# A change to a kernel

A Trainium2 kernel in Tile for eight cores. Each change is traced through the code before it is run; then its result is given, and at the end why.

## The inputs

From the reference program:

~~~python
D_MODEL = 1024
BATCH = 1
SEQ = 512
DEPTH = 1
SB_HEADS = 8
SB_HEAD_DIM = 64
SB_WIDTH = SB_HEADS * SB_HEAD_DIM
SB_BLOCK = 128
POOL_WINDOWS = (2, 4, 8, 16)
POOL_GROUPS = 4
POOL_GROUP_DIM = 64
POOL_WIDTH = POOL_GROUPS * POOL_GROUP_DIM
GM_GROUPS = 4
GM_GROUP_DIM = 64
GM_WIDTH = GM_GROUPS * GM_GROUP_DIM
GM_CHUNK = 128
N_BRANCH = 3
D_FF = 4 * D_MODEL
RMS_EPS = 1e-6
IN_SIZES = (SB_WIDTH, SB_WIDTH, SB_WIDTH, POOL_WIDTH, GM_WIDTH, GM_WIDTH, N_BRANCH * D_MODEL)
D_IN = sum(IN_SIZES)
IN_SPLITS = tuple(int(s) for s in np.cumsum(IN_SIZES)[:-1])
kernel_name = "hybrid_stickbreak_pool_gmlp_block"
_drawn_inputs = setup_float32
def setup_float32(seed: int = 0) -> dict:
    key = jax.random.key(0)
    ks = jax.random.split(key, 18)
    def nrm(k, shape, scale):
        return jax.random.normal(k, shape, jnp.float32) * scale
    def gain(k, shape):
        return 1.0 + 0.05 * jax.random.normal(k, shape, jnp.float32)
    return {
        "x": nrm(ks[0], (BATCH, SEQ, D_MODEL), 1.0),
        "w_in": nrm(ks[1], (DEPTH, D_MODEL, D_IN), D_MODEL ** -0.5),
        "w_pool": nrm(ks[2], (DEPTH, POOL_GROUPS, POOL_GROUP_DIM, POOL_GROUP_DIM), POOL_GROUP_DIM ** -0.5),
        "pool_scale": gain(ks[3], (DEPTH, POOL_WIDTH)),
        "gm_gain": gain(ks[4], (DEPTH, GM_WIDTH)),
        "w_spatial": nrm(ks[5], (DEPTH, GM_GROUPS, GM_CHUNK, GM_CHUNK), GM_CHUNK ** -0.5),
        "b_spatial": gain(ks[6], (DEPTH, GM_GROUPS, GM_CHUNK)),
        "w_br_sb": nrm(ks[7], (DEPTH, SB_WIDTH, D_MODEL), SB_WIDTH ** -0.5),
        "w_br_pool": nrm(ks[8], (DEPTH, POOL_WIDTH, D_MODEL), POOL_WIDTH ** -0.5),
        "w_br_gm": nrm(ks[9], (DEPTH, GM_WIDTH, D_MODEL), GM_WIDTH ** -0.5),
        "w_out": nrm(ks[10], (DEPTH, D_MODEL, D_MODEL), D_MODEL ** -0.5),
        "g_mix_pre": gain(ks[11], (DEPTH, D_MODEL)),
        "g_mix_post": gain(ks[12], (DEPTH, D_MODEL)),
        "g_ff_pre": gain(ks[13], (DEPTH, D_MODEL)),
        "g_ff_post": gain(ks[14], (DEPTH, D_MODEL)),
        "w_ff_in": nrm(ks[15], (DEPTH, D_MODEL, D_FF), D_MODEL ** -0.5),
        "w_ff_out": nrm(ks[16], (DEPTH, D_FF, D_MODEL), D_FF ** -0.5),
    }
def setup_float32(seed=0):
    import zlib
    import numpy as np
    out = dict(_drawn_inputs(seed))
    spreads = {}
    factors = {'gm_gain': 4.758, 'b_spatial': 3.078}
    for name, (base, spread) in spreads.items():
        noise = np.random.default_rng([zlib.crc32(name.encode()), seed]).standard_normal(out[name].shape)
        drawn = base * np.exp(spread * noise) if base else spread * noise
        out[name] = __import__('jax').numpy.asarray(drawn.astype(out[name].dtype))
    for name, factor in factors.items():
        out[name] = (out[name] * factor).astype(out[name].dtype)
    return out
def setup_inputs():
    return {k: jnp.asarray(v).astype(jnp.bfloat16) for k, v in setup_float32(0).items()}
~~~

## The kernel

This version passes the check below.

~~~python
import numpy as np
import ml_dtypes
from concourse import mybir, bass
from concourse import replica_groups as rg
BF = mybir.dt.bfloat16
F32 = mybir.dt.float32
AF = mybir.ActivationFunctionType
OP = mybir.AluOpType
ET = mybir.EngineType
GROUPS = [list(range(8))]
EPS = 1e-6
S8 = ("core_a", "core_b", "hbm")
LNSET = "natural_log_exp_and_others"
GESET = "gelu_apprx_tanh_and_others"
def input_shard_spec():
    return {
        "x": (None, S8, None),
        "w_spatial": (None, None, "hbm", None),
        "b_spatial": (None, None, "hbm"),
        "w_br_sb": (None, None, S8),
        "w_br_pool": (None, None, S8),
        "w_br_gm": (None, None, S8),
        "w_out": (None, S8, None),
        "w_ff_in": (None, None, S8),
        "w_ff_out": (None, S8, None),
    }
def pool_bands():
    b = np.zeros((2, 80, 4, 64), np.float32)
    for v in range(2):
        for g in range(4):
            w = 2 ** (g + 1)
            for t in range(64):
                n = min(t + 1, w) if v == 0 else w
                b[v, t + 17 - w:t + 17, g, t] = 1.0 / n
                b[v, t + 16, g, t] -= 1.0
    return b.astype(ml_dtypes.bfloat16)
def kernel(tc, ins, outs):
    nc = tc.nc
    with tc.sbuf_pool(name="sb", bufs=1) as sb, tc.psum_pool(name="ps", bufs=1) as pp:
        with tc.manual_schedule(engines={ET.PE, ET.Activation, ET.DVE, ET.SP}):
            body(tc, nc, ins, outs[0], sb, pp)
def body(tc, nc, ins, out, sb, pp):
    V, A, G, T, SP = nc.vector, nc.scalar, nc.gpsimd, nc.tensor, nc.sync
    def bank(i, shape, dt=F32):
        return pp.tile(shape, dt, tag=f"b{i}", name=f"b{i}")
    def st(shape, dt, name):
        return sb.tile(shape, dt, name=name)
    def mm(out, lhsT, rhs, start, stop):
        return T.matmul(out, lhsT, rhs, start=start, stop=stop, skip_group_check=True)
    def after(load, dep):
        tc.add_manual_dep(load.ins, dep.ins.name, mybir.DependencyInfo(mybir.DependencyClass.Sync, mybir.DependencyReason.DATA), reason="order")
    def gather(dst, src, pat, stream, **kw):
        with tc.collective(replica_groups=GROUPS, shared_outs=[dst], sems=1, stream=stream) as cc:
            inc = cc.remote_dma_broadcast_einops(dst, src, remote_sem=cc.sems[0], **pat, **kw)
            cc.wait_inc(cc.sems[0], inc, acquire=[dst])
        return cc.last_trigger
    gr1 = st([8, 128], BF, "gr1")
    A.dma_start(out=gr1[:], in_=ins["g_mix_pre"][0].rearrange("(k p) -> k p", p=128))
    A.preload_act_table_set(LNSET)
    xs = st([64, 1024], BF, "xs")
    SP.dma_start(out=xs[:], in_=ins["x"][0])
    wr = ins["w_in"][0].rearrange("(k p) n -> p k n", p=128)
    wqk = st([128, 8, 128], BF, "wqk")
    wv = st([128, 8, 64], BF, "wv")
    wuv = st([128, 8, 512], BF, "wuv")
    SP.dma_start(out=wuv[:, 0:4], in_=wr[:, 0:4, 1792:2304])
    SP.dma_start(out=wuv[:, 4:8], in_=wr[:, 4:8, 1792:2304])
    pid = nc.partition_id()
    SP.dma_start(out=wqk[:, :, 0:64], in_=wr[:, :, bass.ds(pid * 64, 64)])
    SP.dma_start(out=wqk[:, :, 64:128], in_=wr[:, :, bass.ds(pid * 64 + 512, 64)])
    gr = st([20, 128], BF, "gr")
    for i, nm in enumerate(("g_mix_post", "g_ff_pre")):
        SP.dma_start(out=gr[8 * i:8 * i + 8], in_=ins[nm][0].rearrange("(k p) -> k p", p=128))
    for i, nm in enumerate(("pool_scale", "gm_gain")):
        SP.dma_start(out=gr[16 + 2 * i:18 + 2 * i], in_=ins[nm][0].rearrange("(k p) -> k p", p=128))
    wsp = st([64, 4, 128], BF, "wsp")
    bd = st([128, 2, 128], BF, "bd")
    bb = st([128, 2, 64], BF, "bb")
    ident = st([128, 128], BF, "ident")
    dum = st([128, 512], BF, "dum")
    V.memset(dum[:], 0.0)
    pdum = bank(4, [128, 512])
    def dummies(n, b=None):
        p = pdum if b is None else bank(b, [128, 512])
        for i in range(n):
            mm(p[:], dum[:, 0:128], dum[:], True, True)
    G.memset(ident[:], 0.0)
    G.affine_select(out=ident[:], in_=ident[:], compare_op=OP.not_equal, fill=1.0, base=0, pattern=[[-1, 128]], channel_multiplier=1)
    epst = st([128, 1], F32, "epst")
    V.memset(epst[:], 4 * EPS)
    negm = st([128, 128], BF, "negm")
    G.memset(negm[:], 0.0)
    G.affine_select(out=negm[:], in_=negm[:], compare_op=OP.is_gt, fill=-1e30, base=0, pattern=[[1, 128]], channel_multiplier=-1)
    negu = st([128, 128], BF, "negu")
    G.memset(negu[:], -1.0)
    G.affine_select(out=negu[:], in_=negu[:], compare_op=OP.is_ge, fill=0.0, base=0, pattern=[[-1, 128]], channel_multiplier=1)
    causal = st([64, 192], BF, "causal")
    G.memset(causal[:], 1.0)
    G.affine_select(out=causal[:], in_=causal[:], compare_op=OP.is_ge, fill=0.0, base=-64, pattern=[[1, 192]], channel_multiplier=-1)
    nones = st([128, 128], BF, "nones")
    V.memset(nones[:], -1.0)
    ones = st([128, 128], BF, "ones")
    V.memset(ones[:], 1.0)
    hT = st([128, 8, 528], BF, "hT")
    V.memset(hT[:, :, 0:16], 0.0)
    qT = st([128, 512], BF, "qT")
    kT = st([128, 512], BF, "kT")
    vz = st([128, 4, 128], BF, "vz")
    V.memset(qT[64:128], 0.0)
    V.memset(kT[64:128], 0.0)
    V.memset(bd[:], 0.0)
    V.memset(vz[:], 0.0)
    ss2 = st([64, 2], F32, "ss2")
    scr = st([64, 1024], BF, "scr")
    A.activation(scr[:, 0:512], xs[:, 0:512], AF.Square, accum_out=ss2[:, 0:1])
    V.scalar_tensor_tensor(out=scr[:, 512:1024], in0=xs[:, 512:1024], scalar=1.0, in1=xs[:, 512:1024], op0=OP.mult, op1=OP.mult, accum_out=ss2[:, 1:2])
    pg1 = bank(1, [128, 8], BF)
    dummies(3)
    T.transpose(pg1[:], gr1[:], ident[0:8, 0:8])
    g1 = st([128, 8], F32, "g1")
    ssx = st([64, 1], F32, "ssx")
    V.tensor_tensor(ssx[:], ss2[:, 0:1], ss2[:, 1:2], OP.add)
    eps1 = st([64, 1], F32, "eps1")
    V.memset(eps1[:], EPS)
    rsx = st([64, 1], F32, "rsx")
    A.activation(rsx[:], ssx[:], AF.Ln, bias=eps1[:], scale=1.0 / 1024)
    A.activation(rsx[:], rsx[:], AF.Exp, scale=-0.5)
    A.preload_act_table_set(GESET)
    pw = bank(6, [64, 2, 4, 64], BF)
    V.tensor_copy(g1[:], pg1[:])
    dg = st([64, 64], BF, "dg")
    V.tensor_scalar(out=dg[:], in0=ident[0:64, 0:64], scalar1=rsx[:], scalar2=None, op0=OP.mult)
    px = bank(0, [128, 8, 64])
    for k in range(8):
        mm(px[:, k], xs[:, 128 * k:128 * k + 128], dg[:], True, True)
    dummies(1)
    hsr = st([128, 8, 64], BF, "hsr")
    for c in range(2):
        s = slice(4 * c, 4 * c + 4)
        ev1 = V.tensor_tensor(hsr[:, s], px[:, s], g1[:, s].unsqueeze(2).to_broadcast([128, 4, 64]), OP.mult)
        trig = gather(hT[:, s, 16:528], hsr[:, s], dict(repeat="R p k f -> S p k (R f)"), f"h{c}")
    ev = st([128, 2, 8, 256], BF, "ev")
    V.memset(ev[:], 0.0)
    wp = st([128, 8, 256], BF, "wp")
    after(SP.dma_start(out=wv[:], in_=wr[:, :, bass.ds(pid * 64 + 1024, 64)]), ev1)
    SP.dma_start(out=wsp[:], in_=ins["w_spatial"][0].rearrange("g t p -> t g p"))
    SP.dma_start(out=wp[:], in_=wr[:, :, 1536:1792])
    for h in range(2):
        SP.dma_start(out=bb[64 * h:64 * h + 64],
                     in_=ins["b_spatial"][0].rearrange("(t h) s -> h t s", h=2)[h].partition_broadcast(64))
        SP.dma_start(out=bd[64 * h:64 * h + 64, :, 64 * h:64 * h + 64],
                     in_=ins["w_pool"][0].rearrange("(t h) c d -> h c t d", h=2)[h])
    pband = st([80, 4, 64], BF, "pband")
    bands = nc.inline_tensor(pool_bands())
    SP.dma_start(out=pband[:], in_=bands[bass.ds((pid + 7) // 8, 1)].rearrange("v s g t -> s (v g) t"))
    wg = st([128, 3, 8, 128], BF, "wg")
    hp = st([128, 8, 80], BF, "hp")
    with tc.issue_after(trig.ins):
        G.tensor_copy(hp[:, :, 16:80], hsr[:])
    puv = bank(2, [128, 128 + 256])
    pu, pvv = puv[:, 0:128], puv[0:64, 128:384]
    mm(pu[:, 0:64], wuv[:, 0, 0:128], hsr[:, 0], True, False)
    for k in range(8):
        mm(pvv, hsr[:, k], wuv[:, k, 256:512], False, k == 7)
    for k in range(8):
        for t in range(2):
            if k or t:
                mm(pu[:, 64 * t:64 * t + 64], wuv[:, k, 128 * t:128 * t + 128], hsr[:, k], False, k == 7)
    pgv = bank(5, [128, 20], BF)
    T.transpose(pgv[:], gr[:], ident[0:20, 0:20])
    pxo = bank(1, [128, 8, 64], BF)
    for k in range(8):
        T.transpose(pxo[:, k], xs[:, 128 * k:128 * k + 128], ident[0:64, 0:64])
    gu = st([128, 128], F32, "gu")
    gvv = st([64, 256], F32, "gvv")
    A.activation(gvv[:], pvv, AF.Gelu_apprx_tanh)
    A.activation(gu[:], pu, AF.Gelu_apprx_tanh)
    A.preload_act_table_set(LNSET)
    sv = st([64, 1], F32, "sv")
    scv = st([64, 256], F32, "scv")
    V.scalar_tensor_tensor(out=scv[:], in0=gvv[:], scalar=1.0, in1=gvv[:], op0=OP.mult, op1=OP.mult, accum_out=sv[:])
    rsv = st([64, 1], F32, "rsv")
    A.activation(rsv[:], sv[:], AF.Ln, bias=eps1[:], scale=1.0 / 256)
    A.activation(rsv[:], rsv[:], AF.Exp, scale=-0.5)
    pq = [bank(7, [128, 256]), bank(0, [128, 256])]
    for k in range(8):
        for i in (1, 0):
            mm(pq[i][:], wqk[:, k], hT[:, k, 16 + 256 * i:272 + 256 * i], k == 0, k == 7)
    A.activation(qT[0:64, 256:512], pq[1][0:64], AF.Copy, scale=0.125)
    A.activation(kT[0:64, 256:512], pq[1][64:128], AF.Copy)
    V.tensor_copy(kT[0:64, 0:256], pq[0][64:128])
    kev = V.tensor_scalar(out=qT[0:64, 0:256], in0=pq[0][0:64], scalar1=0.125, scalar2=None, op0=OP.mult)
    vn = st([64, 256], BF, "vn")
    vop = V.tensor_scalar(out=vn[:], in0=gvv[:], scalar1=rsv[:], scalar2=None, op0=OP.mult)
    vall = st([64, 8, 256], BF, "vall")
    gather(vall[:], vn[:], dict(repeat="R p f -> S p R f"), "vn")
    vch = st([64, 2, 256], BF, "vch")
    after(SP.dma_start(out=wg[:, 2], in_=wr[:, :, bass.ds(pid * 128 + 2304 + 2048, 128)]), vop)
    gvec = st([128, 20], F32, "gvec")
    V.tensor_copy(gvec[:], pgv[:])
    gpost, g2, psc, gmgain = gvec[:, 0:8], gvec[:, 8:16], gvec[:, 16:18], gvec[:, 18:20]
    xo = st([128, 8, 64], BF, "xo")
    V.tensor_copy(xo[:], pxo[:])
    gpg2 = st([128, 8], F32, "gpg2")
    V.tensor_tensor(gpg2[:], gpost, g2, OP.mult)
    xg2 = st([128, 8, 64], F32, "xg2")
    G.tensor_tensor(xg2[:], xo[:], g2.unsqueeze(2).to_broadcast([128, 8, 64]), OP.mult)
    G.tensor_copy(vch[:], vall[:, bass.ds((pid // 2) * 2, 2)])
    G.tensor_copy(hp[:, :, 0:16], hT[:, :, bass.ds(pid * 64, 16)])
    units = {0: [(2, 256, 512, 0), (3, 384, 512, 256)],
             1: [(1, 256, 512, 0), (0, 256, 512, 256)],
             2: [(0, 0, 256, 0), (1, 128, 256, 256)]}
    width = {0: 384, 1: 512, 2: 384}
    z = {}
    E = st([128, 3, 512], F32, "E")
    L = st([128, 3, 512], BF, "L")
    at = st([128, 3, 512], BF, "at")
    for b in range(3):
        z[b] = bank(3 + b, [128, width[b]])
        first = True
        for (j, t0, t1, o) in units[b]:
            mm(z[b][:, o:o + t1 - t0], kT[:, 128 * j:128 * j + 128], qT[:, t0:t1], first, False)
            first = False
            if t0 <= 128 * j < t1:
                oo = o + 128 * j - t0
                mm(z[b][:, oo:oo + 128], ident[:], negm[:], False, False)
    def softplus(b):
        w = width[b]
        A.activation(E[:, b, 0:w], z[b][:], AF.Exp)
        A.activation(E[:, b, 0:w], E[:, b, 0:w], AF.Ln, bias=1.0)
        return V.scalar_tensor_tensor(out=L[:, b, 0:w], in0=E[:, b, 0:w], scalar=44.0, in1=z[b][:], op0=OP.min, op1=OP.max)
    def prob(b):
        A.activation(at[:, b, 0:width[b]], z[b][:], AF.Exp)
    wvp = bank(1, [128, 4, 64])
    for n in range(4):
        for k in range(8):
            mm(wvp[:, n], hT[:, k, 16 + 128 * n:144 + 128 * n], wv[:, k], n == 0 and k == 0, k == 7)
    wst = st([64, 2, 4, 64], BF, "wst")
    for m in range(2):
        for g in range(4):
            T.transpose(pw[:, m, g], wsp[:, g, 64 * m:64 * m + 64], ident[0:64, 0:64])
    l0 = softplus(0)
    for m in range(2):
        V.tensor_tensor(wst[:, m], pw[:, m], causal[:, bass.ds((pid % 2) * 64 + 64 - 64 * m, 64)].unsqueeze(1).to_broadcast([64, 4, 64]), OP.mult)
    after(SP.dma_start(out=wg[:, 0], in_=wr[:, :, bass.ds(pid * 128 + 2304, 128)]), kev)
    SP.dma_start(out=wg[:, 1], in_=wr[:, :, bass.ds(pid * 128 + 2304 + 1024, 128)])
    mm(z[0][:, 256:384], negu[:], L[:, 0, 256:384], False, True)
    mm(z[0][:, 128:256], nones[:], L[:, 0, 256:384], False, False)
    mm(z[0][:, 0:256], negu[:], L[:, 0, 0:256], False, True)
    l1 = softplus(1)
    V.tensor_copy(vz[:, :, 0:64], wvp[:])
    prob(0)
    pmx = bank(2, [128, 2, 64])
    for g in range(4):
        q = slice(64 * (g % 2), 64 * (g % 2) + 64)
        for m in range(2):
            mm(pmx[q, g // 2], vch[:, m, 64 * g:64 * g + 64], wst[:, m, g], g < 2 and m == 0, m == 1)
    ppl = bank(0, [80, 256])
    def pproj(k0, k1):
        for k in range(k0, k1):
            mm(ppl[:], hp[:, k], wp[:, k], k == 0, k == 7)
    pproj(0, 5)
    for (o, own) in ((0, False), (256, True)):
        mm(z[1][:, o + 128:o + 256], nones[:], L[:, 0, 256:384], False, False)
        mm(z[1][:, o:o + 256], nones[:], L[:, 0, 0:256], False, False)
        if own:
            mm(z[1][:, o:o + 256], nones[:], L[:, 1, 0:256], False, False)
        mm(z[1][:, o:o + 256], negu[:], L[:, 1, o:o + 256], False, True)
    pproj(5, 8)
    l2 = softplus(2)
    prob(1)
    gm_ = st([128, 2, 64], F32, "gm_")
    gmt = st([128, 2, 64], BF, "gmt")
    V.tensor_tensor(gm_[:], pmx[:], gmgain.unsqueeze(2).to_broadcast([128, 2, 64]), OP.mult)
    V.tensor_tensor(gm_[:], gm_[:], bb[:], OP.add)
    V.tensor_tensor(gmt[:].rearrange("p t f -> p (t f)"), gm_[:].rearrange("p t f -> p (t f)"), gu[:], OP.mult)
    opg = st([128, 4, 512], BF, "opg")
    gather(opg[:, 2:4], gmt[:], dict(repeat="R p t f -> S p t (R f)"), "gm")
    P = st([80, 256], BF, "P")
    pmb = st([128, 2, 64], BF, "pmb")
    mm(z[2][:, 256:384], negu[:], L[:, 2, 256:384], False, True)
    mm(z[2][:, 128:256], nones[:], L[:, 2, 256:384], False, False)
    mm(z[2][:, 0:256], negu[:], L[:, 2, 0:256], False, True)
    prob(2)
    A.preload_act_table_set(GESET)
    def halves(ap):
        return ap.rearrange("p k (r h f) -> p k h r f", h=2, f=32)
    hTv = halves(hT[:, :, 16:528])
    th = st([128, 2, 3, 256], BF, "th")
    sg = st([128, 3, 256], F32, "sg")
    mg = st([128, 2, 3, 256], BF, "mg")
    mT = st([128, 2, 256], BF, "mT")
    pg, br = {}, {}
    def gate(hf, b, bk, ks=(0, 8)):
        if ks[0] == 0:
            pg[hf, b] = bank(bk, [128, 8, 32])
        for k in range(*ks):
            mm(pg[hf, b][:], wg[:, b, k], hTv[:, k, hf], k == 0, k == 7)
        if ks[1] == 8:
            p = pg[hf, b][:].rearrange("p r f -> p (r f)")
            if hf == 0:
                A.activation(th[:, hf, b], p, AF.Tanh, scale=0.5)
            else:
                A.activation(sg[:, b], p, AF.Exp, scale=-1.0)
    def sigmoid(b, part=None):
        if part != 1:
            A.activation(sg[:, b], sg[:, b], AF.Ln, bias=1.0)
        if part != 0:
            A.activation(th[:, 1, b], sg[:, b], AF.Exp, scale=-1.0)
    po = bank(1, [128, 512])
    oT = st([64, 512], BF, "oT")
    osb = st([128, 4, 512], BF, "osb")
    pat_o = dict(repeat="R (p c) f -> S (R p) c f", sizes={"c": 4})
    mm(po[:, 256:512], vz[:, 2], at[:, 0, 0:256], True, False)
    mm(po[:, 384:512], vz[:, 3], at[:, 0, 256:384], False, False)
    mm(po[:, 256:512], vz[:, 1], at[:, 1, 0:256], False, False)
    mm(po[:, 256:512], vz[:, 0], at[:, 1, 256:512], False, True)
    oev0 = V.tensor_copy(oT[:, 256:512], po[0:64, 256:512])
    V.tensor_copy(P[:], ppl[:])
    gather(osb[:, :, 256:512], oT[:, 256:512], pat_o, "oa")
    gate(0, 2, 6, (0, 4))
    mm(po[:, 0:256], vz[:, 0], at[:, 2, 0:256], False, False)
    mm(po[:, 128:256], vz[:, 1], at[:, 2, 256:384], False, True)
    oev = V.tensor_copy(oT[:, 0:256], po[0:64, 0:256])
    gather(osb[:, :, 0:256], oT[:, 0:256], pat_o, "ob")
    pwin = bank(2, [128, 2, 64])
    for g in range(4):
        mm(pwin[64 * (g % 2):64 * (g % 2) + 64, g // 2], P[:, 64 * g:64 * g + 64], pband[:, g], g < 2, True)
    V.tensor_copy(pmb[:], pwin[:])
    gate(0, 2, 6, (4, 8))
    pl = bank(2, [128, 2, 64])
    for t in range(2):
        mm(pl[:, t], bd[:, t], pmb[:, t], t == 0, True)
    plm = st([128, 2, 64], BF, "plm")
    ple = V.tensor_tensor(plm[:], pl[:], psc.unsqueeze(2).to_broadcast([128, 2, 64]), OP.mult)
    gather(opg[:, 0:2], plm[:], dict(repeat="R p t f -> S p t (R f)"), "pl")
    wbs = st([128, 4, 128], BF, "wbs")
    wbp = st([128, 4, 128], BF, "wbp")
    wo = st([128, 1024], BF, "wo")
    gfb = st([128, 256], BF, "gfb")
    SP.dma_start(out=wbp[:, 2:4], in_=ins["w_br_gm"][0].rearrange("(t p) n -> p t n", p=128))
    after(SP.dma_start(out=wbs[:], in_=ins["w_br_sb"][0].rearrange("(P c) n -> P c n", c=4)), oev0)
    after(SP.dma_start(out=wbp[:, 0:2], in_=ins["w_br_pool"][0].rearrange("(t p) n -> p t n", p=128)), oev)
    SP.dma_start(out=wo[:], in_=ins["w_out"][0])
    gfsrc = ins["g_ff_post"][0].rearrange("(q c) -> q c", q=4)
    SP.dma_start(out=gfb[:], in_=gfsrc.partition_broadcast(32))
    w1 = st([128, 8, 512], BF, "w1")
    w2 = st([128, 4, 1024], BF, "w2")
    w1r = ins["w_ff_in"][0].rearrange("(k p) n -> p k n", p=128)
    w2r = ins["w_ff_out"][0].rearrange("(m p) n -> p m n", p=128)
    def load_w1(ks, dep):
        for k in ks:
            ld = SP.dma_start(out=w1[:, 2 * k:2 * k + 2], in_=w1r[:, 2 * k:2 * k + 2])
            if k == ks[0]:
                after(ld, dep)
    def load_w2(ks, dep=None):
        for k in ks:
            ld = SP.dma_start(out=w2[:, k], in_=w2r[:, k])
            if dep is not None and k == ks[0]:
                after(ld, dep)
    load_w1((0, 1), ple)
    quad = st([128, 128], F32, "quad")
    qtab = nc.inline_tensor(np.kron(np.eye(32), np.ones((4, 4))).astype(np.float32))
    SP.dma_start(out=quad[:], in_=qtab[:])
    osv, opv = halves(osb[:]), halves(opg[:])
    def branch(hf, b, bk):
        br[hf, b] = bank(bk, [128, 8, 32])
        nk = 4 if b == 0 else 2
        for k in range(nk):
            lhs = wbs[:, k] if b == 0 else wbp[:, 2 * (b - 1) + k]
            rhs = osv[:, k, hf] if b == 0 else opv[:, 2 * (b - 1) + k, hf]
            mm(br[hf, b][:], lhs, rhs, k == 0, k == nk - 1)
    def gating(hf, b):
        V.scalar_tensor_tensor(out=mg[:, hf, b], in0=th[:, hf, b], scalar=1.0 if hf == 0 else 2.0, in1=br[hf, b][:].rearrange("p r f -> p (r f)"),
                               op0=OP.add if hf == 0 else OP.mult, op1=OP.mult)
    def merge(hf):
        gating(hf, 2)
        gating(hf, 0)
        V.tensor_tensor(mg[:, hf, 2], mg[:, hf, 2], mg[:, hf, 0], OP.add)
        gating(hf, 1)
        V.tensor_tensor(mT[:, hf], mg[:, hf, 1], mg[:, hf, 2], OP.add)
    yo = st([128, 2, 8, 256], BF, "yo")
    ry = st([128, 2, 8, 8, 32], BF, "ry")
    a2a = dict(rearrange="R p n (S f) -> S p R n f")
    sq = st([128, 2, 8, 32], BF, "sq")
    yg = st([128, 2, 8, 32], F32, "yg")
    ygg = st([128, 2, 8, 32], F32, "ygg")
    rs = st([128, 2, 32], F32, "rs")
    hs = st([128, 2, 8, 32], BF, "hs")
    h2 = st([128, 2, 8, 256], BF, "h2")
    py, pss = {}, {}
    def yproj(hf, banks):
        for i in range(4):
            pn = bank(banks[i], [128, 2, 256])
            for n in (2 * i, 2 * i + 1):
                mm(pn[:, n % 2], wo[:, 128 * n:128 * n + 128], mT[:, hf], n % 2 == 0, True)
            ns = slice(2 * i, 2 * i + 2)
            if i % 2 == 0:
                A.activation(yo[:, hf, ns], pn[:], AF.Copy)
            else:
                e = V.tensor_copy(yo[:, hf, ns], pn[:])
            gather(ry[:, hf, :, ns], yo[:, hf, ns], a2a, f"y{hf}{i}")
        return e
    def ysum(hf, i, bk, cs=(0, 1)):
        if cs[0] == 0:
            py[hf, i] = bank(bk, [128, 4, 32])
        for c in cs:
            for r in range(8):
                mm(py[hf, i][:, 2 * c:2 * c + 2], ident[:], ry[:, hf, r, 4 * i + 2 * c:4 * i + 2 * c + 2], c == 0 and r == 0, r == 7)
        if cs[-1] == 0:
            return
        h = slice(4 * i, 4 * i + 4)
        A.activation(sq[:, hf, h], py[hf, i][:], AF.Square)
        V.tensor_tensor(ygg[:, hf, h], py[hf, i][:], gpg2[:, h].unsqueeze(2).to_broadcast([128, 4, 32]), OP.mult)
    def ystat(hf, bk):
        pss[hf] = bank(bk, [128, 32])
        for n in range(8):
            mm(pss[hf][:], ones[:], sq[:, hf, n], n == 0, n == 7)
        A.activation(rs[:, hf], pss[hf][:], AF.Ln, bias=epst[:], scale=1.0 / 1024)
        A.activation(rs[:, hf], rs[:, hf], AF.Exp, scale=-0.5)
    def hidden(hf):
        f = slice(32 * hf, 32 * hf + 32)
        rsb = rs[:, hf].unsqueeze(1).to_broadcast([128, 4, 32])
        hh = [slice(0, 4), slice(4, 8)]
        for s in hh:
            V.tensor_tensor(ygg[:, hf, s], ygg[:, hf, s], rsb, OP.mult)
        for c, s in enumerate(hh):
            V.tensor_tensor(hs[:, hf, s], ygg[:, hf, s], xg2[:, s, f], OP.add)
            gather(h2[:, hf, s], hs[:, hf, s], dict(repeat="R p k f -> S p k (R f)"), f"d{hf}{c}")
    x2 = st([128, 2, 2, 32, 4], BF, "x2")
    x2n = st([128, 2, 256], BF, "x2n")
    s2 = st([128, 2], F32, "s2")
    ev2 = st([128, 2], F32, "ev2")
    v2 = st([128, 2], F32, "v2")
    scr2 = st([128, 256], F32, "scr2")
    def residual(hf):
        f = slice(32 * hf, 32 * hf + 32)
        rsb = rs[:, hf].unsqueeze(1).to_broadcast([128, 8, 32])
        for i in range(2):
            h = slice(4 * i, 4 * i + 4)
            V.tensor_tensor(yg[:, hf, h], py[hf, i][:], gpost[:, h].unsqueeze(2).to_broadcast([128, 4, 32]), OP.mult)
        V.tensor_tensor(yg[:, hf], yg[:, hf], rsb, OP.mult)
        V.tensor_tensor(x2[:, hf].rearrange("p j f q -> p q j f"), yg[:, hf].rearrange("p (q j) f -> p q j f", j=2), xo[:, :, f].rearrange("p (q j) f -> p q j f", j=2), OP.add)
    def xnat(hf, bk):
        px2 = bank(bk, [128, 2, 128], BF)
        for j in range(2):
            T.transpose(px2[:, j], x2[:, hf, j].rearrange("p f q -> p (f q)"), ident[:])
        V.tensor_copy(x2n[:, hf], px2[:].rearrange("p j f -> p (j f)"))
    hid = st([128, 2, 4, 256], BF, "hid")
    rl = st([128, 2, 4, 256], BF, "rl")
    ph = {}
    def ff1(hf, b, hooks=()):
        ph[hf] = [bank(i, [128, 2, 256]) for i in b]
        order = [(k, m) for k in range(4) for m in range(4)] + [(k, m) for mp in range(2) for k in range(4, 8) for m in (2 * mp, 2 * mp + 1)]
        hooks = dict(hooks)
        for i, (k, m) in enumerate(order):
            mm(ph[hf][m // 2][:, m % 2], w1[:, k, 128 * m:128 * m + 128], h2[:, hf, k], k == 0 and m % 2 == 0, k == 7)
            if i + 1 in hooks:
                hooks[i + 1]()
    def relu(hf, i):
        A.activation(rl[:, hf, 2 * i:2 * i + 2], ph[hf][i][:], AF.Relu)
        V.tensor_tensor(hid[:, hf, 2 * i:2 * i + 2], rl[:, hf, 2 * i:2 * i + 2], rl[:, hf, 2 * i:2 * i + 2], OP.mult)
    gate(0, 0, 7)
    branch(0, 2, 3)
    gate(0, 1, 0)
    A.preload_act_table_set(LNSET)
    branch(0, 0, 4)
    branch(0, 1, 5)
    merge(0)
    gate(1, 2, 1, (0, 6))
    dep = yproj(0, (2, 6, 7, 0))
    load_w1((2, 3), dep)
    load_w2((0, 1))
    gate(1, 2, 1, (6, 8))
    sigmoid(2)
    gate(1, 0, 3)
    ysum(0, 0, 4, (0,))
    gate(1, 1, 5, (0, 2))
    ysum(0, 0, 4, (1,))
    gate(1, 1, 5, (2, 4))
    sigmoid(0)
    ysum(0, 1, 2)
    gate(1, 1, 5, (4, 8))
    ystat(0, 0)
    sigmoid(1)
    branch(1, 2, 1)
    branch(1, 0, 7)
    branch(1, 1, 6)
    dummies(4, 0)
    gating(1, 2)
    hidden(0)
    gating(1, 0)
    G.tensor_tensor(mg[:, 1, 2], mg[:, 1, 2], mg[:, 1, 0], OP.add)
    gating(1, 1)
    V.tensor_tensor(mT[:, 1], mg[:, 1, 1], mg[:, 1, 2], OP.add)
    dep = yproj(1, (3, 5, 0, 1))
    load_w2((2, 3), dep)
    residual(0)
    def hook1():
        ysum(1, 0, 3)
        ysum(1, 1, 5)
    ff1(0, (7, 6), ((20, hook1), (24, lambda: relu(0, 0)), (26, lambda: ystat(1, 0))))
    hidden(1)
    relu(0, 1)
    yp0 = st([128, 2, 8, 32, 4], BF, "yp0")
    yp1 = st([128, 2, 2, 8, 16, 4], BF, "yp1")
    rec0 = st([128, 2, 8, 128], BF, "rec0")
    rec1 = st([128, 2, 2, 8, 64], BF, "rec1")
    pf = {}
    sf = st([128, 2, 2], F32, "sf")
    fg = st([128, 2, 2, 128], F32, "fg")
    ff = st([128, 2], F32, "ff")
    e2e = dict(rearrange="R p (S x) -> S p R x")
    def collect(hf, sl):
        own, others = ev[sl, hf, 0], ev[sl, hf, 1:8]
        with tc.collective(replica_groups=GROUPS, shared_outs=[others], sems=1, stream=f"f{hf}{sl.start}") as cc:
            for arm in tc.SwitchCoreId([ET.Pool]):
                rank = arm.logical % 8
                node = arm.node_id_4
                def phys(r):
                    return rg.logical_to_physical_core_id(arm.logical - rank + r, node)
                if rank:
                    peer = rg.CoreAddress.from_physical(phys(0))
                    cc.remote_dma(ev[sl, hf, rank], own, remote_sem=cc.sems[0], pid=peer.pnc, routing_id=peer.rid,
                                  dma_engine_mask=rg.get_dma_mask_from_physical(arm.pa.phys, phys(0)))
                else:
                    cc.wait_entry_barrier(synchronizes=[others])
                    total = sum(rg.get_dma_mask_from_physical(phys(r), arm.pa.phys).bit_count() for r in range(1, 8))
                    cc.wait_inc(cc.sems[0], total, acquire=[others])
    ov = out[0].rearrange("(r h s) (q j) -> h (s q) r j", r=8, h=2, q=4)
    ALL = slice(0, 128)
    def evac(eng, dst, pn, f):
        o, i = dst.rearrange("p s f q -> p q s f"), pn[:].rearrange("p q (s f) -> p q s f", f=f)
        if eng is V:
            return V.tensor_copy(o, i)
        else:
            return A.activation(o, i, AF.Copy)
    def ff2a(j, banks, engs):
        pn = [bank(b, [128, 2, 256]) for b in banks]
        order = [(qp, m) for mp in range(2) for qp in range(2) for m in (2 * mp, 2 * mp + 1)] if j == 0 else [(qp, m) for qp in range(2) for m in range(4)]
        for qp, m in order:
            for q in range(2):
                n = 4 * qp + 2 * q + j
                mm(pn[qp][:, q], w2[:, m, 128 * n:128 * n + 128], hid[:, 0, m], m == 0 and q == 0, m == 3)
            if m == 3:
                evac(engs[qp], yp0[:, j, :, :, 2 * qp:2 * qp + 2], pn[qp], 32)
        gather(rec0[:, j], yp0[:, j].rearrange("p s f q -> p (s f q)"), e2e, f"e{j}")
    def ff2b(c, j, banks, engs):
        w = 4 // len(banks)
        for b in range(len(banks)):
            pn = bank(banks[b], [128, w, 128])
            for m in range(4):
                for q in range(w):
                    n = 2 * (b * w + q) + j
                    mm(pn[:, q], w2[:, m, 128 * n:128 * n + 128], hid[:, 1, m].rearrange("p (r f) -> p r f", f=32)[:, :, 16 * c:16 * c + 16],
                       m == 0 and q == 0, m == 3)
            e = evac(engs[b], yp1[:, c, j, :, :, b * w:b * w + w], pn, 16)
        gather(rec1[:, c, j], yp1[:, c, j].rearrange("p s f q -> p (s f q)"), e2e, f"e{c}{j}")
        return e
    def ffsum(key, j, bk, sl, src):
        pf[key, j] = bank(bk, [128, 128])
        for r in range(8):
            mm(pf[key, j][sl], src[:, r], ident[:], r == 0, r == 7)
        hf = key[0]
        A.activation(scr2[sl, 0:128], pf[key, j][sl], AF.Square, accum_out=sf[sl, hf, j:j + 1])
        V.tensor_tensor(fg[sl, hf, j], pf[key, j][sl], gfb[sl, 128 * j:128 * j + 128], OP.mult)
    def final(hf, sl, engs, last):
        psf = bank(7, [128, 1])
        for j in range(2):
            mm(psf[sl], quad[sl, sl], sf[sl, hf, j:j + 1], j == 0, j == 1)
        A.activation(ff[sl, hf:hf + 1], psf[sl], AF.Ln, bias=ev2[sl, hf:hf + 1], scale=1.0 / 1024)
        A.activation(ff[sl, hf:hf + 1], ff[sl, hf:hf + 1], AF.Exp, scale=-0.5)
        V.scalar_tensor_tensor(out=ev[sl, hf, 0], in0=fg[sl, hf].rearrange("p j i -> p (j i)"), scalar=ff[sl, hf:hf + 1], in1=x2n[sl, hf], op0=OP.mult, op1=OP.add)
        collect(hf, sl)
        n = 8 // len(engs)
        for i, eng in enumerate(engs):
            ld = eng.dma_start(out=ov[hf, sl, n * i:n * i + n], in_=ev[sl, hf, n * i:n * i + n])
            after(ld, last)
    ff2a(0, (1, 2), (A, V))
    xnat(0, 4)
    residual(1)
    ff1(1, (7, 0), ((24, lambda: relu(1, 0)),))
    relu(1, 1)
    xnat(1, 4)
    for hf in range(2):
        A.activation(scr2[:], x2n[:, hf], AF.Square, accum_out=s2[:, hf:hf + 1])
    ff2a(1, (6, 1), (V, A))
    ps2 = bank(4, [128, 2])
    mm(ps2[:], quad[:], s2[:], True, True)
    V.tensor_scalar(out=v2[:], in0=ps2[:], scalar1=1.0 / 1024, scalar2=EPS, op0=OP.mult, op1=OP.add)
    V.scalar_tensor_tensor(out=ev2[:], in0=v2[:], scalar=EPS, in1=v2[:], op0=OP.mult, op1=OP.mult)
    C0, C1 = slice(0, 64), slice(64, 128)
    ff2b(0, 0, (3,), (V,))
    ffsum((0,), 0, 2, ALL, rec0[:, 0])
    ff2b(0, 1, (5,), (A,))
    ffsum((0,), 1, 6, ALL, rec0[:, 1])
    ff2b(1, 0, (0,), (V,))
    last = ff2b(1, 1, (1, 3), (A, V))
    ffsum((1, 0), 0, 4, C0, rec1[:, 0, 0])
    final(0, ALL, (SP,), last)
    ffsum((1, 0), 1, 4, C0, rec1[:, 0, 1])
    final(1, C0, (SP,), last)
    ffsum((1, 1), 0, 2, C1, rec1[:, 1, 0])
    ffsum((1, 1), 1, 5, C1, rec1[:, 1, 1])
    final(1, C1, (SP, A), last)
~~~

## The check

Each version is built for the chip and then run in the instruction-level simulator with its race detector on. The run must end, and the outputs must be finite and agree with the reference within bounds. A version can fail by a data race, a semaphore race, a deadlock, NaN or inf, wrong values, a read of memory that it has not written, or a refusal by the build. The simulator fills memory that was never written with NaN and refuses most reads of bytes that still belong to an earlier tile. Tile gives a tile its slot at its first write; tiles of one tag take their slots in the order in which the code first writes them, while other ready work may be reordered; a deadlock over slots is found when the kernel is built.

## Change 1, to the kernel above

~~~diff
--- before.py
+++ after.py
@@ -462,9 +462,10 @@
         V.tensor_tensor(hid[:, hf, 2 * i:2 * i + 2], rl[:, hf, 2 * i:2 * i + 2], rl[:, hf, 2 * i:2 * i + 2], OP.mult)
     gate(0, 0, 7)
     branch(0, 2, 3)
-    gate(0, 1, 0)
+    gate(0, 1, 0, (0, 4))
+    branch(0, 0, 4)
+    gate(0, 1, 0, (4, 8))
     A.preload_act_table_set(LNSET)
-    branch(0, 0, 4)
     branch(0, 1, 5)
     merge(0)
     gate(1, 2, 1, (0, 6))
@@ -473,33 +474,33 @@
     load_w2((0, 1))
     gate(1, 2, 1, (6, 8))
     sigmoid(2)
-    gate(1, 0, 3)
+    gate(1, 0, 3, (0, 6))
     ysum(0, 0, 4, (0,))
-    gate(1, 1, 5, (0, 2))
+    gate(1, 0, 3, (6, 8))
     ysum(0, 0, 4, (1,))
-    gate(1, 1, 5, (2, 4))
+    branch(1, 2, 1)
+    ysum(0, 1, 2)
     sigmoid(0)
-    ysum(0, 1, 2)
-    gate(1, 1, 5, (4, 8))
+    branch(1, 0, 7)
+    gating(1, 2)
     ystat(0, 0)
-    sigmoid(1)
-    branch(1, 2, 1)
-    branch(1, 0, 7)
-    branch(1, 1, 6)
-    dummies(4, 0)
-    gating(1, 2)
-    hidden(0)
+    gate(1, 1, 5)
     gating(1, 0)
     G.tensor_tensor(mg[:, 1, 2], mg[:, 1, 2], mg[:, 1, 0], OP.add)
+    hidden(0)
+    branch(1, 1, 6)
+    dummies(3, 0)
+    sigmoid(1)
     gating(1, 1)
     V.tensor_tensor(mT[:, 1], mg[:, 1, 1], mg[:, 1, 2], OP.add)
-    dep = yproj(1, (3, 5, 0, 1))
-    load_w2((2, 3), dep)
-    residual(0)
+    def hook0():
+        dep = yproj(1, (3, 5, 0, 1))
+        load_w2((2, 3), dep)
+        residual(0)
     def hook1():
         ysum(1, 0, 3)
         ysum(1, 1, 5)
-    ff1(0, (7, 6), ((20, hook1), (24, lambda: relu(0, 0)), (26, lambda: ystat(1, 0))))
+    ff1(0, (7, 4), ((8, hook0), (20, hook1), (24, lambda: relu(0, 0)), (26, lambda: ystat(1, 0))))
     hidden(1)
     relu(0, 1)
     yp0 = st([128, 2, 8, 32, 4], BF, "yp0")
@@ -577,11 +578,11 @@
             ld = eng.dma_start(out=ov[hf, sl, n * i:n * i + n], in_=ev[sl, hf, n * i:n * i + n])
             after(ld, last)
     ff2a(0, (1, 2), (A, V))
-    xnat(0, 4)
+    xnat(0, 6)
     residual(1)
     ff1(1, (7, 0), ((24, lambda: relu(1, 0)),))
     relu(1, 1)
-    xnat(1, 4)
+    xnat(1, 6)
     for hf in range(2):
         A.activation(scr2[:], x2n[:, hf], AF.Square, accum_out=s2[:, hf:hf + 1])
     ff2a(1, (6, 1), (V, A))
@@ -596,10 +597,10 @@
     ffsum((0,), 1, 6, ALL, rec0[:, 1])
     ff2b(1, 0, (0,), (V,))
     last = ff2b(1, 1, (1, 3), (A, V))
+    final(0, ALL, (SP,), last)
     ffsum((1, 0), 0, 4, C0, rec1[:, 0, 0])
-    final(0, ALL, (SP,), last)
-    ffsum((1, 0), 1, 4, C0, rec1[:, 0, 1])
+    ffsum((1, 0), 1, 6, C0, rec1[:, 0, 1])
+    ffsum((1, 1), 0, 2, C1, rec1[:, 1, 0])
     final(1, C0, (SP,), last)
-    ffsum((1, 1), 0, 2, C1, rec1[:, 1, 0])
     ffsum((1, 1), 1, 5, C1, rec1[:, 1, 1])
     final(1, C1, (SP, A), last)
~~~

### Trace

1. Hunks in order.
- H1: `gate(0,1,0)` is split into k 0..3 and k 4..7 with `branch(0,0,4)` between; banks b0, b4; the LNSET preload now follows both.
- H2a: `gate(1,0,3)` is split; `branch(1,2,1)`, `branch(1,0,7)`, `gating(1,2)` and `gating(1,0)` move earlier; `gate(1,1,5)`, `sigmoid(1)` and `branch(1,1,6)` move later; `dummies(3,0)`.
- H2b: `yproj(1,(3,5,0,1))`, `load_w2((2,3))` and `residual(0)` move into `hook0`, called after 8 matmuls of `ff1(0)`; the `ff1(0)` banks go from (7,6) to (7,4).
- H3: `xnat(0)` and `xnat(1)` move from b4 to b6.
- H4: `final(0)` moves ahead of `ffsum((1,0),0,4)`; `ffsum((1,0),1)` moves from b4 to b6; `ffsum((1,1),0,2)` moves ahead of `final(1,C0)`.

2. Slots. The pool is `tc.psum_pool(name="ps", bufs=1)` and `bank` uses `tag=f"b{i}"`, so each tag has one slot. A new tile of a tag gets its slot at its first write, after all accessors of the previous tile finish. `tc.manual_schedule` names PE, Activation, DVE and SP, which is read here as program order on those engines.

3. H1. Does the interleave break accumulation? `pg[0,1]` sits in b0 with `k == 0` as start. `br[0,0]` sits in b4 with its own start. The Trainium skill, page "PSUM — Partial Sum Buffer", states that a first matmul clears written-bits only in the bank holding its output, so b0 keeps its bits. The second call has `ks[0] == 4` and reuses `pg[hf, b]`. Its Tanh is issued before `A.preload_act_table_set(LNSET)`, while GESET is active. The previous b4 tile is `z[1]`, last read by `prob(1)` much earlier. H1 is sound.

4. H2a, bank by bank.
- b3: `pg[1,0]` follows `br[0,2]`, read in `merge(0)`. It takes k 0..5, then 6..7, then the Exp into `sg[:,0]`, and `sigmoid(0)` comes after.
- b4: `py[0,0]` follows `br[0,0]`, read in `merge(0)`. Calls c=0 and c=1 write it.
- b1: `br[1,2]` follows `pg[1,2]`, whose Exp was issued in `gate(1,2,1,(6,8))`. `gating(1,2)` reads `th[:,1,2]`, written by `sigmoid(2)`.
- b2: `py[0,1]` follows the yproj(0) tile i=0, already evacuated.
- b7: `br[1,0]` follows yproj(0) i=2. `gating(1,0)` comes after `sigmoid(0)`.
- b0: `pss[0]` follows yproj(0) i=3. `sq[:,0]` is complete after both ysum halves. The `dummies(3,0)` tile waits on the Ln reading `pss[0]`, which precedes it in ACT order.
- b5: `pg[1,1]` follows `br[0,1]`, read in `merge(0)`. `sigmoid(1)` then `gating(1,1)` follow.
- b6: `br[1,1]` follows yproj(0) i=1.
- `hidden(0)` needs `rs[:,0]` and `ygg[:,0]`, both written earlier. The G add on `mg[:,1,2]` follows both gatings.
Every release in this stretch depends only on earlier instructions.

5. H2b, the b4 tile. `ph[0] = [bank(7), bank(4)]`. The order list starts (0,0),(0,1),(0,2),(0,3),(1,0)... and the output is `ph[hf][m // 2]`. Trip 1 (m=0) writes b7 and trip 3 (k=0, m=2) is the first write of `ph[0][1]` in b4. That write needs the previous b4 tile, `py[0,0]`, released.

6. Who reads `py[0,0]`? The `sq` Square and the `ygg` multiply in `ysum` read it, both earlier. `residual(0)` also reads it: `V.tensor_tensor(yg[:, hf, h], py[hf, i][:], gpost...)` for i=0. `residual(0)` now sits in `hook0`, traced at `i + 1 == 8`, five matmuls after trip 3. Before the change `residual(0)` preceded `ff1`, and ff1 used b6, so b4 was untouched until `xnat(0,4)`.

7. Could the late read still run first, with PE stalling at trip 3 until DVE reaches `residual(0)`? The DVE order inside `hook0` is `yproj(1,...)` first: for i=1 and i=3, `e = V.tensor_copy(yo[:, hf, ns], pn[:])`, then the `residual(0)` instructions. Those copies read `pn` in b5 and b1, written by `mm(pn[:, n % 2], wo[...], mT[:, hf], ...)`, which stand in PE order after ff1 trip 8. The Trainium skill, page "PSUM — Partial Sum Buffer", states that the VectorE queue is strict FIFO and that matmuls start and complete in program order. The chain is:
- ff1 trip 3 waits for the release of `py[0,0]` (b4);
- the release waits for the DVE read in `residual(0)`;
- that read stands behind the DVE copy of yproj(1) i=1;
- that copy waits for the yproj(1) matmuls into b5;
- those matmuls stand behind ff1 trip 3 on PE.
The chain closes on itself.

8. Is there a line that breaks it? b4 has one slot, no copy of `py[0,0]` is made before `ff1`, and both PE and DVE are in the manual-schedule set. Free reordering of PE would let the yproj(1) matmuls go ahead of trip 3, but the manual schedule is taken to rule that out. The implementation of `manual_schedule` is not printed. By the stated rule, a slot deadlock is found at build.

9. The other `hook0` banks. b3 follows `pg[1,0]`, b5 follows `pg[1,1]`, b0 follows the dummies tile, and b1 follows `br[1,2]`; all their readers were traced earlier. b7 `ph[0][0]` follows `br[1,0]`, read by `gating(1,0)`. In `hook1`, `py[1,0]` in b3 and `py[1,1]` in b5 follow the yproj(1) tiles evacuated in `hook0`. `py[0,1]` in b2 is next replaced in `ff2a(0)`, after `residual(0)`. `w1` is loaded by `load_w1((0,1))` and `load_w1((2,3))` before ff1. `w2[:,2:4]` is loaded in `hook0`, before `ff2a`. None of these adds a fault.

10. H3. `px2` in b6 follows `br[1,1]`, read by `gating(1,1)`. The second `px2` follows the first, copied to `x2n[:,0]`. `ff2a(1,(6,1))` then waits on the copy in `xnat(1)`, traced before it. `ps2` in b4 follows `ph[0][1]`, read by `relu(0,1)`. No cycle arises here.

11. H4. `final(0,ALL)` needs `sf[:,0,0:2]`, `fg[:,0]` and `ev2`, written by the two `ffsum((0,),...)` calls and the `ev2` line, all earlier. `pf[(1,0),1]` in b6 follows `pf[(0,),1]`, read inside its own ffsum. `pf[(1,1),0]` in b2 follows `pf[(0,),0]` likewise. `final(1,C0)` reads only rows 0..63 of `sf`, `fg` and `x2n`, written by the two C0 calls. `final(1,C1)` follows both C1 calls. H4 is consistent.

12. Weighing. H1, H2a, H3 and H4 close. One fault remains: `ph[0][1]` takes b4 while `py[0,0]` still has a reader traced later, and the in-order PE and DVE streams turn that into the cycle of step 7. It holds on every schedule that keeps program order on those two engines. A builder that instead rejects the late read of a replaced tile would give a refusal or a stale-tile read, which ranks lower. The forecast is a slot deadlock reported at build.

Verdict before the run: it deadlocks (chance of passing: 5 in 100).

### Result

The version deadlocked.

~~~text
concourse.bass_interp.DeadlockException: Deadlock detected!
Tile b4_714 (needed by I-717, InstMatmult from kernel.py::49) is waiting for a slot of tag 'b4' (without tag= or offset=, a tile's tag is its name) of pool 'ps' (bufs=1); all of that tag's slots are held by b4_613.
If the tiles on a line above must be live at the same time, raise bufs= for their tag or give some of them another tag.
Core 0, ins I-718, InstMatmult from kernel.py::49 deadlocked waiting for instruction I-717, InstMatmult from kernel.py::49 to start in instruction I-718
[cut]
~~~

## Trying a fix

Step 7 found this cycle. I-717 is trip 3 of `ff1(0)`, `b4_714` is `ph[0][1]`, `b4_613` is `py[0,0]`, and I-718 on core 0 is trip 4. The late read in `hook0` must precede `ff1`; moving it keeps the change's banks and interleave.

~~~diff
--- before.py
+++ after.py
@@ -489,4 +489,5 @@
     G.tensor_tensor(mg[:, 1, 2], mg[:, 1, 2], mg[:, 1, 0], OP.add)
     hidden(0)
+    residual(0)
     branch(1, 1, 6)
     dummies(3, 0)
@@ -497,5 +498,4 @@
         dep = yproj(1, (3, 5, 0, 1))
         load_w2((2, 3), dep)
-        residual(0)
     def hook1():
         ysum(1, 0, 3)
~~~

After `hidden(0)`, `residual(0)` has both `py[0,0]` and `py[0,1]`, `rs[:, 0]`, `gpost` and `xo`, and none depends on `ff1`. Both readers of b4 then stand before trip 3, so its slot frees without `yproj(1)`. No tile or tag is added. The remaining risk is a second fault in the moved hooks or the reordered tail; steps 9 to 11 held on recount, so a pass is likely. Chance of passing: 90 in 100.

The patched version passed the check.

The run confirms that moving `residual(0)` breaks the slot cycle; the patched version was not run on a chip. It cures the fault. It gives up the change's place for `residual(0)` behind `yproj(1)`: the DVE work now stands ahead of `gating(1, 1)`, although, with `ff1(0)` in b4, only its `py[0,0]` read had to move. "must precede `ff1`" is false: keeping b6 for `ff1(0)` would also do. "Both readers of b4" are three. "steps 9 to 11 held" overlooks `x2n`, which `xnat` writes.

## Why change 1 failed

The deciding rule comes from the check's statement: a tile takes its tag's slot at its first write, so where the tag has one slot, every accessor of the tag's previous tile must be able to finish without work that stands behind that write. Before the change two things protected these lines: `residual(0)` preceded `ff1(0, (7, 6), ...)`, and b4 was next written in `xnat(0, 4)`.

On a chip. The build stops while the instructions are being ordered, so no program exists and nothing reaches a chip.

The trace in hindsight. The forecast was right, and by the real cause; steps 5 to 7 decided it. Two details are false, and neither touches the cause. Step 4 places the `dummies(3, 0)` tile in ACT order, but its matmuls run on PE and the Ln precedes them in the code. Step 11 counts `x2n` among what the two C0 calls write, but `xnat(1, 6)` writes `x2n[:, 1]`. Steps 2 and 8 rested on the unprinted `manual_schedule` keeping program order on PE and DVE; the deadlock bears that out. The alternative in step 12, a refusal or a stale-tile read, did not occur. The patched version passed with the lines cleared in steps 3, 4, 10 and 11 unchanged, apart from the earlier place of `residual(0)`, and no second fault showed.

To carry over. When a change gives a new tile a single-slot tag under a manual schedule, or moves an access into a later hook, list every access to the tag's previous tile. Check that none depends, directly or through its engine's order, on work that stands behind the new tile's first write.
